# A change to a kernel

A Trainium2 kernel in Tile for eight cores. Each change is traced through the code before it is run; then its result is given, and at the end why.

## The inputs

From the reference program:

~~~python
D_MODEL = 1024
BATCH = 1
SEQ = 512
DEPTH = 2
CONV_WIDTH = 512
CONV_KSIZE = 3
ATTN_HEADS = 8
HEAD_DIM = 64
ATTN_WIDTH = ATTN_HEADS * HEAD_DIM
IDX_HEADS = 8
IDX_DIM = 64
INDEX_TOPK = 256
Q_BLOCK = 128
ROPE_THETA = 10000.0
POOL_WINDOWS = (2, 4, 8, 16)
POOL_GROUPS = 4
POOL_WIDTH = 512
POOL_GROUP_DIM = POOL_WIDTH // POOL_GROUPS
N_BRANCHES = 3
RMS_EPS = 1e-6
IN_SPLITS = (CONV_WIDTH, CONV_WIDTH, CONV_WIDTH, CONV_WIDTH,
             ATTN_WIDTH, ATTN_WIDTH, ATTN_WIDTH, ATTN_WIDTH,
             IDX_HEADS * IDX_DIM, IDX_DIM, IDX_HEADS,
             POOL_WIDTH, POOL_WIDTH,
             N_BRANCHES * D_MODEL)
IN_WIDTH = 4 * CONV_WIDTH + 4 * ATTN_WIDTH + IDX_HEADS * IDX_DIM + IDX_DIM + IDX_HEADS + 2 * POOL_WIDTH + N_BRANCHES * D_MODEL
kernel_name = "hybrid_gated_conv_dsa_pool_trunk"
_drawn_inputs = setup_float32
def setup_float32(seed: int = 0) -> dict:
    key = jax.random.key(0)
    ks = jax.random.split(key, 13)
    f32 = jnp.float32
    L = DEPTH
    return {
        "x": jax.random.normal(ks[0], (BATCH, SEQ, D_MODEL), f32),
        "norm_g": 1.0 + 0.1 * jax.random.normal(ks[1], (L, D_MODEL), f32),
        "w_in": jax.random.normal(ks[2], (L, D_MODEL, IN_WIDTH), f32) * D_MODEL ** -0.5,
        "conv_w": jax.random.normal(ks[3], (L, CONV_KSIZE, CONV_WIDTH), f32) * CONV_KSIZE ** -0.5,
        "w_out_conv": jax.random.normal(ks[4], (L, CONV_WIDTH, D_MODEL), f32) * CONV_WIDTH ** -0.5,
        "q_norm_g": 1.0 + 0.1 * jax.random.normal(ks[5], (L, HEAD_DIM), f32),
        "k_norm_g": 1.0 + 0.1 * jax.random.normal(ks[6], (L, HEAD_DIM), f32),
        "w_out_attn": jax.random.normal(ks[7], (L, ATTN_WIDTH, D_MODEL), f32) * ATTN_WIDTH ** -0.5,
        "pool_w": jax.random.normal(ks[8], (L, POOL_GROUPS, POOL_GROUP_DIM, POOL_GROUP_DIM), f32) * POOL_GROUP_DIM ** -0.5,
        "pool_scale": 1.0 + 0.1 * jax.random.normal(ks[9], (L, POOL_WIDTH), f32),
        "w_out_pool": jax.random.normal(ks[10], (L, POOL_WIDTH, D_MODEL), f32) * POOL_WIDTH ** -0.5,
        "w_o": jax.random.normal(ks[11], (L, D_MODEL, D_MODEL), f32) * D_MODEL ** -0.5,
    }
def setup_float32(seed=0):
    import zlib
    import numpy as np
    out = dict(_drawn_inputs(seed))
    spreads = {}
    factors = {'q_norm_g': 6.33, 'k_norm_g': 7.092}
    for name, (base, spread) in spreads.items():
        noise = np.random.default_rng([zlib.crc32(name.encode()), seed]).standard_normal(out[name].shape)
        drawn = base * np.exp(spread * noise) if base else spread * noise
        out[name] = __import__('jax').numpy.asarray(drawn.astype(out[name].dtype))
    for name, factor in factors.items():
        out[name] = (out[name] * factor).astype(out[name].dtype)
    return out
def setup_inputs():
    return {k: jnp.asarray(v).astype(jnp.bfloat16) for k, v in setup_float32(0).items()}
~~~

## The kernel

This version passes the check below. Parts that the changes do not touch are left out, as marked.

~~~python
from contextlib import nullcontext
import math
import numpy as np
import ml_dtypes
from concourse import mybir
import concourse.bass as bass
from concourse.libnrt import CoreAddress, logical_to_physical_core_id, get_dma_mask_from_physical as mask
A = mybir.AluOpType
F = mybir.ActivationFunctionType
X = mybir.AxisListType
bf = mybir.dt.bfloat16
f16 = mybir.dt.float16
f32 = mybir.dt.float32
f8 = mybir.dt.float16
G = [list(range(8))]
NEG = -1e30
def input_shard_spec():
    return {"x": (None, ("core_a", "core_b", "hbm"), None)}
def _tables():
    inv = 1.0 / (10000.0 ** (np.arange(0, 64, 2, dtype=np.float32) / np.float32(64)))
    ang = np.arange(512, dtype=np.float32)[:, None] * inv[None, :].astype(np.float32)
    c, s = np.cos(ang).T, np.sin(ang).T
    C = np.concatenate([c, c, c, c], 0).astype(np.float32)
    S = np.concatenate([-s, s, -s, s], 0).astype(np.float32)
# ... lines 25 to 45 left out
def kernel(tc, ins, outs):
# ... lines 47 to 55 left out
    with tc.sbuf_pool(name="cst", bufs=1) as K, tc.sbuf_pool(name="wts", bufs=1) as W, \
            tc.sbuf_pool(name="act", bufs=1) as P, tc.sbuf_pool(name="tmp", bufs=1) as T, \
            tc.psum_pool(name="psc", bufs=4) as QS, tc.psum_pool(name="ppj", bufs=4) as QP:
        def ld(shape, src, dt, name, pool=K):
            t = pool.tile(shape, dt, name=name)
            nc.sync.dma_start(out=t[:], in_=src)
            return t
        def exchange(dst, src, stream, behind=None, **pat):
            slots = 20 if not opened else 1
            opened.append(stream)
            with (tc.issue_after(behind.ins) if behind is not None else nullcontext()), tc.collective(replica_groups=G, shared_outs=[dst], sems=slots, stream=f"{stream}{len(opened)}") as cc:
                r = cc.sems[-1]
                inc = cc.remote_dma_broadcast_einops(dst, src, remote_sem=r, **pat)
                trig.append(cc.triggers[-1])
                return cc.wait_inc(r, inc, acquire=[dst])
        mhalf = K.tile([128, 8], f32, name="mhalf")
        nc.vector.memset(mhalf[:], -0.5)
        warmed = T.tile([128, 1], f32, name="warmed")
        nc.scalar.activation(out=warmed[:], in_=mhalf[:, 0:1], func=F.Square)
        hh = P.tile([128, 8, 64], f16, name="hh")
        nc.vector.memset(hh[:], 0.0)
        ones = K.tile([128, 1], f32, name="ones")
        nc.vector.memset(ones[:], 1.0)
        idb = K.tile([128, 128], bf, name="idb")
        nc.scalar.dma_start(out=idb[:], in_=dident[:, :])
        x_own = ld([64, 1024], ins["x"][0], bf, "x_own")
        stg0 = K.tile([16, 128], bf, name="stg0")
        nc.scalar.dma_start(out=stg0[:], in_=ins["norm_g"][:, :].rearrange("l (k p) -> (l k) p", p=128))
        pid_act = nc.scalar.partition_id()
        tb = K.tile([128, 384], f32, name="tb")
        nc.scalar.dma_start(out=tb[:], in_=dcore[bass.ds(pid_act, 1)].rearrange("a p f -> (a p) f"))
        Co, So, cmask = tb[:, 0:64], tb[:, 64:128], tb[:, 128:384]
        idt = K.tile([128, 128], f32, name="idt")
        nc.gpsimd.tensor_copy(idt[:], idb[:])
        permt = K.tile([128, 128], f32, name="permt")
        hv2 = lambda z: z.rearrange("p (g h d) -> p g h d", g=2, h=2)
        nc.gpsimd.tensor_copy(hv2(permt[:]), hv2(idt[:])[:, :, ::-1, :])
        selt = K.tile([128, 2, 64], f16, name="selt")
        stg = K.tile([32, 128], bf, name="stg")
        nc.vector.memset(stg[:], 0.0)
        gnb = K.tile([128, 2, 2, 64], bf, name="gnb")
        chain = []
        opened = []
        trig = []
        gate = [None]
        deep = [3]
        def stream(dst, src):
            depth = deep[0]
            d = nc.sync.dma_start(out=dst, in_=src)
            if len(chain) >= depth:
                after(d, chain[-depth])
            if gate[0] is not None:
                after(d, gate[0])
                gate[0] = None
            chain.append(d)
        def after(d, e):
            tc.add_manual_dep(d.ins, e.ins.name, mybir.DependencyInfo(mybir.DependencyClass.Sync, mybir.DependencyReason.DATA), reason="pace")
# ... lines 113 to 115 left out
        def load(l, *names):
            w, wi = wl[l], w_in[l]
            def piece(t, lo, start, n, k0=0, k1=8):
                src = wi[:, k0:k1, start:start + n] if isinstance(start, int) else wi[:, k0:k1, bass.ds(start, n)]
                stream(t[:, k0:k1, lo:lo + n], src)
            for nm in names:
                if nm == "idx":
                    w["ikw"] = W.tile([128, 8, 72], bf, name=f"wikw{l}")
                    w["idx"] = W.tile([128, 8, 512], bf, name=f"widx{l}", tag="widxA" if l == 0 else "widxB")
                    w["ikr"] = W.tile([128, 8, 2, 64], bf, name=f"wikr{l}", tag="wikr")
                    piece(w["ikw"], 0, 4608, 72)
                    for k in range(0, 8, 2):
                        piece(w["idx"], 0, 4096, 512, k, k + 2)
                elif nm in ("kq", "cA", "cB", "ag"):
                    w[nm] = W.tile([128, 8, 128], bf, name=f"w{nm}{l}")
                    for i, c in enumerate({"kq": (2560, 2048), "cA": (512, 0), "cB": (1024, 1536), "ag": (3584, 5192)}[nm]):
                        piece(w[nm], 64 * i, pid * 64 + c, 64)
                elif nm == "uv":
                    w["uv"] = W.tile([128, 8, 192], bf, name=f"wuv{l}")
                    piece(w["uv"], 0, grp * 128 + 4680, 128)
                elif nm == "v":
                    piece(w["uv"], 128, pid * 64 + 3072, 64)
                elif nm == "mg":
                    w["mg"] = W.tile([128, 8, 384], bf, name=f"wmg{l}")
                    for k in (0, 4):
                        piece(w["mg"], 0, pid * 384 + 5704, 384, k, k + 4)
                elif nm == "pw":
                    w["pw"] = W.tile([128, 64], bf, name=f"wpw{l}")
                    stream(w["pw"][:], ins["pool_w"][l, bass.ds(grp, 1), :, bass.ds(half * 64, 64)].rearrange("g c d -> (g c) d"))
                else:
                    key = {"oc": "w_out_conv", "op": "w_out_pool", "oa": "w_out_attn"}.get(nm, "w_o")
                    lo, hi = {"wo": (0, l), "wo2": (l, 7), "wo3": (7, 8)}.get(nm, (0, 4))
                    if key == "w_o":
                        src = ins[key][l].rearrange("(k p) n -> p k n", p=128)
                    else:
                        src = ins[key][l].rearrange("(p k) n -> p k n", k=4)
                    if lo == 0:
                        w[nm] = W.tile([128, 8 if nm == "wo" else 4, 1024], bf, name=f"w{nm}")
                    for k in range(lo, hi):
                        stream(w[nm[:2]][:, k], src[:, k])
        def rotate(l):
            eng = nc.gpsimd
            src, dst = wl[l]["ikw"][:, :, 0:64], wl[l]["ikr"]
            eng.tensor_copy(dst[:, :, 0, :], src)
            eng.tensor_copy(dst[:, :, 1, :].rearrange("p k (h d) -> p k h d", h=2), src.rearrange("p k (h d) -> p k h d", h=2)[:, :, ::-1, :])
# ... lines 161 to 163 left out
        ropet = K.tile([128, 2, 4, 64], f32, name="ropet")
        bandt = K.tile([128, 272], f16, name="bandt")
        def small_tables():
            stream(ropet[:], drope[:, :, :, :])
            for i, key in enumerate(("k_norm_g", "q_norm_g")):
                nc.sync.dma_start(out=gnb[:, :, i, :], in_=ins[key][:, :].unsqueeze(0).to_broadcast([128, 2, 64]))
            nc.sync.dma_start(out=stg[18:24, 0:64], in_=ins["conv_w"][:, :, bass.ds(pid * 64, 64)].rearrange("l j c -> (l j) c"))
            nc.sync.dma_start(out=stg[24:26, 64:128], in_=ins["pool_scale"][:, bass.ds(pid * 64, 64)])
            nc.sync.dma_start(out=bandt[:], in_=dband[bass.ds(pid, 1)].rearrange("a p f -> (a p) f"))
        jt = QS.tile([128, 512], f32, name="sc")
        def keep(n, pt):
            for _ in range(n):
                nc.tensor.matmul(pt[:], hh[:, 0:2, :].rearrange("p a b -> p (a b)"), hh[:].rearrange("p a b -> p (a b)"), start=True, stop=True)
        fl = lambda z: z.rearrange("p a b -> p (a b)")
        keep(6, jt)
        gt = K.tile([128, 32], f32, name="gt")
        xT = K.tile([128, 8, 64], f32, name="xT0")
        rotate(0)
        id16 = K.tile([128, 128], f16, name="id16")
        id2 = K.tile([128, 128], f32, name="id2")
        idh = K.tile([128, 128], f16, name="idh")
        def idents():
            nc.gpsimd.tensor_scalar(out=id16[:], in0=idt[:], scalar1=0.5, scalar2=None, op0=A.mult)
            nc.gpsimd.tensor_scalar(out=id2[:], in0=idt[:], scalar1=2.0, scalar2=None, op0=A.mult)
            for a in range(2):
                nc.gpsimd.tensor_scalar(out=selt[:, a, :], in0=idt[:, 64 * a:64 * a + 64], scalar1=1024.0, scalar2=None, op0=A.mult)
            nc.gpsimd.tensor_copy(idh[:], idt[:])
        def tables0():
            pg2 = QP.tile([128, 32], bf, name="pj")
            nc.tensor.transpose(pg2[:], stg[:], idb[0:32, 0:32])
            nc.scalar.activation(out=gt[:, 16:32], in_=pg2[:, 16:32], func=F.Copy, scale=0.5)
            for i in range(6):
                nc.scalar.activation(out=cdiag[:, i, :], in_=idt[0:64, 0:64], func=F.Copy, scale=gt[0:64, 18 + i:19 + i])
        def tables(l):
            nc.gpsimd.tensor_scalar(out=gnb[:, l, 1, :], in0=gnb[:, l, 1, :], scalar1=0.125, scalar2=None, op0=A.mult)
            for i in range(2):
                nc.gpsimd.tensor_tensor(out=rg[:, l, 0, :, i, :], in0=ropet[:, 0], in1=gnb[:, l, i, :].unsqueeze(1).to_broadcast([128, 4, 64]), op=A.mult)
                gr = gnb[:, l, i, :].rearrange("p (h d) -> p h d", h=2)[:, ::-1, :]
                nc.gpsimd.tensor_tensor(out=rg[:, l, 1, :, i, :].rearrange("p b (h d) -> p b h d", h=2), in0=ropet[:, 1].rearrange("p b (h d) -> p b h d", h=2), in1=gr.unsqueeze(1).to_broadcast([128, 4, 2, 32]), op=A.mult)
        rg = K.tile([128, 2, 2, 4, 2, 64], f32, name="rg")
        cdiag = K.tile([64, 6, 64], f16, name="cdiag")
        def layer(l, xT):
            w = wl[l]
            last = l == 1
            xg = T.tile([128, 8, 64], f32, name="xg", tag="f", bufs=6)
            xh = P.tile([128, 8, 64], f16, name="xh")
            xl = P.tile([128, 8, 64], f16, name="xl")
            hs = [slice(0, 4), slice(4, 8)]
            gl = gt[:, l * 8:l * 8 + 8]
            jt2 = QS.tile([128, 512], f32, name="sc")
            if not last:
                pg = QP.tile([128, 16], bf, name="pj")
                nc.tensor.transpose(pg[:], stg0[:], idb[0:16, 0:16])
                nc.vector.tensor_copy(gt[:, 0:16], pg[:])
                px = QP.tile([128, 8, 64], bf, name="pj")
                for k in range(8):
                    nc.tensor.transpose(px[:, k, :], x_own[:, k * 128:(k + 1) * 128], idb[0:64, 0:64])
            ssum = T.tile([64, 1], f32, name="ssum")
            if last:
                sq = T.tile([128, 8, 64], f32, name="sq", tag="f", bufs=6)
                pst = QP.tile([64, 1], f32, name="pj")
                for h in hs:
                    nc.scalar.activation(out=sq[:, h], in_=xT[:, h], func=F.Square)
                keep(2, jt2)
                for k in range(8):
                    nc.tensor.matmul(pst[:], sq[:, k, :], ones[:], start=k == 0, stop=k == 7)
            else:
                pst = ssum
                sq = T.tile([64, 1024], bf, name="sq", tag="f", bufs=6)
                nc.scalar.activation(out=sq[:], in_=x_own[:], func=F.Square, accum_out=ssum[:])
            ms = T.tile([64, 1], f32, name="ms")
            rs = T.tile([64, 1], f32, name="rs")
            def rstd():
                nc.vector.tensor_scalar(out=ms[:], in0=pst[:], scalar1=1.0 / 1024, scalar2=1e-6, op0=A.mult, op1=A.add)
                nc.gpsimd.tensor_tensor(out=rs[:], in0=ms[:], in1=mhalf[0:64, 0:1], op=A.pow)
            for h in hs:
                nc.vector.tensor_tensor(out=xg[:, h], in0=(xT if last else px)[:, h], in1=gl[:, h].unsqueeze(2).to_broadcast([128, 4, 64]), op=A.mult)
            for h in hs:
                nc.scalar.copy(out=xh[:, h], in_=xg[:, h])
            if not last:
                nc.scalar.copy(out=xT[:], in_=px[:])
                rstd()
            for h in hs:
                nc.vector.tensor_tensor(out=xl[:, h], in0=xg[:, h], in1=xh[:, h], op=A.subtract)
            if last:
                rstd()
            if not last:
                keep(3, jt2)
            wx = w["idx"]
            pik = QP.tile([128, 64], f32, name="pj")
            for n, hx in enumerate((xh, xl)):
                for k in range(8):
                    nc.tensor.matmul(pik[:], w["ikr"][:, k].rearrange("p a d -> p (a d)"), hx[:, k, :], start=n + k == 0, stop=n + k == 8)
            k1 = T.tile([64, 64], f32, name="k1")
            nc.vector.tensor_tensor(out=k1[:], in0=pik[0:64, :], in1=Co[0:64, :], op=A.mult)
            k2 = T.tile([64, 64], f32, name="k2")
            nc.vector.tensor_tensor(out=k2[:], in0=pik[64:128, :], in1=So[64:128, :], op=A.mult)
            nc.vector.tensor_tensor(out=k1[:], in0=k1[:], in1=k2[:], op=A.add)
            pis = [QS.tile([128, 2, 64], f32, name="sc") for _ in range(2)]
            p32 = T.tile([128, 4, 64], f32, name="p32")
            piw = QP.tile([128, 8], f32, name="pj")
            prs = QP.tile([128, 64], f32, name="pj")
            def iproj(ks, j2):
                for k in ks:
                    for j in range(2):
                        for n, hx in enumerate((xh, xl)):
                            c = (2 * j2 + j) * 128
                            nc.tensor.matmul(pis[j2][:, j, :], wx[:, k, c:c + 128], hx[:, k, :], start=k + j + n == 0, stop=k + j + n == 9)
            def iweights():
                for par in range(2):
                    for n, hx in enumerate((xh, xl)):
                        for k in range(8):
                            nc.tensor.matmul(piw[64 * par:64 * par + 64, :], hx[:, k, :], w["ikw"][:, k, 64:72], start=n + k == 0, stop=n + k == 8)
            if last:
                iproj(range(4), 0)
            nc.tensor.matmul(prs[:], rs[:].to_broadcast([64, 128]), idt[0:64, 0:64], start=True, stop=True)
            if last:
                iproj(range(4, 8), 0)
                iproj(range(8), 1)
            else:
                for k in (0, 2, 4):
                    for j2 in range(2):
# ... lines 286 to 288 left out
            k3 = T.tile([128, 64], f32, name="k3")
            for a in range(2):
                nc.vector.tensor_tensor(out=k3[64 * a:64 * a + 64, :], in0=k1[:], in1=prs[64 * a:64 * a + 64, :], op=A.mult)
            ikx = P.tile([128, 2, 64], f16, name="ikx")
            nc.vector.tensor_copy(ikx[:, 0, :], k3[:])
            nc.vector.tensor_tensor(out=ikx[:, 1, :], in0=k3[:], in1=ikx[:, 0, :], op=A.subtract)
            IK = P.tile([128, 2, 8, 64], f16, name="IK")
            exchange(IK[:], ikx[:], "ik", repeat="R p c t -> S p c R t")
            gate[0] = nc.vector.tensor_tensor(out=hh[:], in0=xg[:], in1=prs[:].unsqueeze(1).to_broadcast([128, 8, 64]), op=A.mult)
            hT = P.tile([128, 8, 8, 64], f16, name="hT", tag="hT")
            exchange(hT[:], hh[:], "h", repeat="R p k t -> S p k R t")
            if last:
                deep[0] = 6
                load(1, "v", "ag", "pw", "cA", "cB", "mg", "oc", "op", "oa", "wo")
            else:
                deep[0] = 5
                load(0, "uv", "v", "pw")
                small_tables()
                load(0, "ag", "cA", "cB", "mg", "oc", "op", "oa", "wo")
                deep[0] = 3
            hTf = hT[:].rearrange("p k r t -> p k (r t)")
            if last:
                with tc.issue_after(trig[-1].ins):
                    nc.gpsimd.memset(OX, 0.0)
            if not last:
                with tc.issue_after(trig[-1].ins):
                    idents()
                    tables(0)
            t1 = T.tile([128, 4, 64], f32, name="t1")
            t2 = T.tile([128, 4, 64], f32, name="t2")
            iqx = P.tile([128, 2, 4, 64], f16, name="iqx")
            iwa = P.tile([128, 8], f32, name="iwa")
            def fold_t():
                pt = QP.tile([128, 8, 128], bf, name="pj")
                for k in range(8):
                    nc.tensor.transpose(pt[:, k, :], w["uv"][:, k, 0:128], idb[:])
                return pt
            def fold_c(pt):
                wuT = T.tile([128, 8, 128], bf, name="wuT", tag="f", bufs=6)
                for h in range(2):
                    nc.scalar.copy(out=wuT[:, 4 * h:4 * h + 4], in_=pt[:, 4 * h:4 * h + 4])
                return wuT
            bc = lambda z: z[:].unsqueeze(1).to_broadcast([128, 2, 64])
            js = [slice(0, 2), slice(2, 4)]
            prots = [QS.tile([128, 2, 64], f32, name="sc") for _ in range(2)]
            for hf, jj in enumerate(js):
                nc.scalar.copy(out=p32[:, jj], in_=pis[hf][:])
                nc.tensor.matmul(fl(prots[hf][:]), permt[:], fl(p32[:, jj]), start=True, stop=True)
            iweights()
            nc.scalar.copy(out=iwa[:], in_=piw[:])
            V = lambda o, a, b, op: nc.vector.tensor_tensor(out=o, in0=a, in1=b, op=op)
            ja, jb = js
            V(t1[:, ja], p32[:, ja], bc(Co), A.mult)
            V(t2[:, ja], prots[0][:], bc(So), A.mult)
            V(t1[:, jb], p32[:, jb], bc(Co), A.mult)
            V(iqx[:, 0, ja], t1[:, ja], t2[:, ja], A.add)
            V(t2[:, jb], prots[1][:], bc(So), A.mult)
            V(t1[:, ja], t1[:, ja], iqx[:, 0, ja], A.subtract)
            V(iqx[:, 0, jb], t1[:, jb], t2[:, jb], A.add)
            V(iqx[:, 1, ja], t1[:, ja], t2[:, ja], A.add)
            V(t1[:, jb], t1[:, jb], iqx[:, 0, jb], A.subtract)
            V(iqx[:, 1, jb], t1[:, jb], t2[:, jb], A.add)
            accs = [cmask, None]
            for h in range(8):
                j, r0 = h // 2, 64 * (h % 2)
                ps = QS.tile([128, 256], f32, name="sc")
                for n, (a, b) in enumerate(((0, 0), (1, 0), (0, 1))):
                    for g in range(2):
                        nc.tensor.matmul(ps[64 * g:64 * g + 64, :], iqx[r0:r0 + 64, a, j, :], IK[r0:r0 + 64, b, 4 * g:4 * g + 4].rearrange("p r t -> p (r t)"), start=n == 0, stop=n == 2)
                rl = T.tile([128, 256], f32, name="rl", bufs=3)
                nc.scalar.activation(out=rl[:], in_=ps[:], func=F.Relu)
                nacc = T.tile([128, 256], f32, name=f"acc{h % 2}", bufs=2)
                if accs[h % 2] is None:
                    nc.vector.tensor_scalar(out=nacc[:], in0=rl[:], scalar1=iwa[:, h:h + 1], scalar2=None, op0=A.mult)
                else:
                    nc.vector.scalar_tensor_tensor(out=nacc[:], in0=rl[:], scalar=iwa[:, h:h + 1], in1=accs[h % 2][:], op0=A.mult, op1=A.add)
                accs[h % 2] = nacc
                if last and h == 4:
                    put = fold_t()
            sco = P.tile([128, 256], f32, name="sco")
            nc.vector.tensor_tensor(out=sco[:], in0=accs[0][:], in1=accs[1][:], op=A.add)
            wk = T.tile([128, 256], f32, name="wk")
            top = T.tile([128, 128], f32, name="top")
# ... lines 372 to 377 left out
            mx = T.tile([128, 128], f32, name="mx")
            for a in range(2):
                nc.vector.scalar_tensor_tensor(out=mx[64 * a:64 * a + 64, :], in0=top[0:64, :], scalar=-1e29, in1=top[64:128, ::-1], op0=A.max, op1=A.max)
            thr = T.tile([128, 1], f32, name="thr")
            nc.vector.tensor_reduce(out=thr[:], in_=mx[:], axis=X.X, op=A.min)
            mb = P.tile([128, 256], f16, name="mb")
            mbi = nc.vector.tensor_scalar(out=mb[:], in0=sco[:], scalar1=thr[:], scalar2=-28672.0, op0=A.is_lt, op1=A.mult)
            def proj(nm, c0=0, ks=range(8), pt=None):
                if pt is None:
                    pt = QP.tile([128, 512], f32, name="pj")
                for k in ks:
                    nc.tensor.matmul(pt[:], w[nm][:, k, c0:c0 + 128], hTf[:, k, :], start=k == 0, stop=k == 7)
                return pt
            pk = QP.tile([128, 4, 2, 64], f32, name="pj")
            for i in range(4):
                for k in range(8):
                    nc.tensor.matmul(fl(pk[:, i]), hTf[:, k, 128 * i:128 * i + 128], w["kq"][:, k, :], start=k == 0, stop=k == 7)
            kqs = T.tile([128, 4, 2, 64], f32, name="kqs", tag="f", bufs=6)
            nc.scalar.copy(out=kqs[:], in_=pk[:])
            mss = T.tile([128, 4, 2], f32, name="mss")
            junk = T.tile([128, 64], f32, name="junk")
            wuT = fold_c(put if last else fold_t())
            wpp = W.tile([128, 8, 64], f16, name="wpp")
            vus = [P.tile([128, 4, 64], f16, name=f"vu{a}") for a in range(2)]
            def vu(a):
                pv = QP.tile([128, 4, 64], f32, name="pj")
                for i in range(4):
                    for k in range(8):
                        nc.tensor.matmul(pv[:, i, :], hTf[:, k, 128 * i:128 * i + 128], wpp[:, k, :] if a else w["uv"][:, k, 128:192], start=k == 0, stop=k == 7)
                nc.scalar.copy(out=vus[a][:], in_=pv[:])
            vu(0)
            pwp = QP.tile([128, 8, 64], f32, name="pj")
            for k in range(8):
                nc.tensor.matmul(pwp[:, k, :], wuT[:, k, :], w["pw"][:], start=True, stop=True)
            nc.scalar.copy(out=wpp[:], in_=pwp[:])
            for i in range(4):
                for b in range(2):
                    nc.scalar.activation(out=junk[:], in_=kqs[:, i, b, :], func=F.Square, accum_out=mss[:, i, b:b + 1])
            pa = proj("ag")
            ms2 = T.tile([128, 4, 2], f32, name="ms2")
            nc.gpsimd.tensor_scalar(out=ms2[:], in0=mss[:], scalar1=1.0 / 64, scalar2=1e-6, op0=A.mult, op1=A.add)
            rss = T.tile([128, 4, 2], f32, name="rss")
            nc.gpsimd.tensor_tensor(out=fl(rss[:]), in0=fl(ms2[:]), in1=mhalf[:], op=A.pow)
            u1 = T.tile([128, 4, 2, 64], f32, name="u1", tag="f", bufs=6)
            nc.gpsimd.tensor_tensor(out=u1[:], in0=kqs[:], in1=rg[:, l, 0], op=A.mult)
            u2 = T.tile([128, 4, 2, 64], f32, name="u2", tag="f", bufs=6)
# ... lines 424 to 427 left out
            kqx = T.tile([128, 4, 5, 64], f16, name="kqx")
            ta = T.tile([128, 512], f16, name="ta")
            nc.scalar.activation(out=ta[:], in_=pa[:], func=F.Tanh, scale=0.5)
            pas = T.tile([128, 512], f16, name="pas")
# ... lines 432 to 438 left out
            pm = QP.tile([128, 512], f32, name="pj")
# ... lines 440 to 443 left out
            pms = T.tile([128, 512], f16, name="pms")
# ... lines 445 to 448 left out
            sg = T.tile([128, 512], f16, name="sg")
            nc.gpsimd.tensor_tensor(out=sg[:], in0=ta[:], in1=pas[:], op=A.mult)
            yc = P.tile([128, 512], f16, name="yc")
            yci = nc.gpsimd.tensor_tensor(out=yc[64:128, :], in0=pms[64:128, :], in1=sg[64:128, :], op=A.mult)
            YC = P.tile([128, 4, 64], f16, name="YC")
            exchange(YC[:], yc[64:128, :], "yc", behind=yci, rearrange="R (b k) (S t) -> S (R b) k t", sizes={"b": 16})
            cA = T.tile([128, 512], f32, name="cA", tag="f", bufs=6)
            nc.scalar.copy(out=cA[:], in_=pA[:])
            mgs = [P.tile([128, 512], f16, name=f"mg{b}") for b in range(3)]
            def mgt(b, pt):
                nc.scalar.activation(out=mgs[b][:], in_=pt[:], func=F.Tanh, scale=0.5)
            pmg0 = proj("mg", 0)
            pkT = QP.tile([128, 2, 512], f16, name="pj")
            pkL = QP.tile([64, 512], f16, name="pj")
# ... lines 463 to 467 left out
            kqT = P.tile([128, 2, 512], f16, name="kqT")
            klT = P.tile([64, 512], f16, name="klT")
            cB = T.tile([128, 512], f32, name="cB", tag="f", bufs=6)
            nc.scalar.copy(out=cB[:], in_=pB[:])
            tg = T.tile([128, 512], f16, name="tg")
# ... lines 473 to 477 left out
            z = T.tile([128, 514], f16, name="z")
            nc.gpsimd.memset(z[:, 0:2], 0.0)
            nc.gpsimd.tensor_tensor(out=z[:, 2:514], in0=cA[:], in1=cB[:], op=A.mult)
            gb = T.tile([64, 512], f16, name="gb")
            gbi = nc.gpsimd.tensor_tensor(out=gb[:], in0=tg[64:128, :], in1=z[64:128, 2:514], op=A.mult)
            MG = P.tile([128, 8, 3, 64], f16, name="MG")
            MGq = MG[:].rearrange("p r j t -> p (r j t)")
            def mgx(b, behind):
                exchange(MG[:, :, b, :], mgs[b][:], f"mg{b}", behind=behind, rearrange="R p (S t) -> S p R t")
            MB = P.tile([128, 8, 256], f16, name="MB")
# ... lines 488 to 492 left out
            pc = QP.tile([64, 512], f32, name="pj")
            for j in range(3):
                nc.tensor.matmul(pc[:], cdiag[:, 3 * l + j, :], z[0:64, j:j + 512], start=j == 0, stop=j == 2)
            pcs = T.tile([64, 512], f16, name="pcs")
            nc.scalar.copy(out=pcs[:], in_=pc[:])
            ya = P.tile([64, 512], f16, name="ya")
# ... lines 499 to 502 left out
            YA = P.tile([128, 4, 64], f16, name="YA")
# ... lines 504 to 507 left out
            for i in order:
                n = 128 * (i + 1)
                pss[i] = QS.tile([128, 512], f32, name="sc")
                nc.tensor.matmul(pss[i][:, 0:n], kqT[:, 1, 128 * i:128 * i + 128], kqT[:, 0, 0:n], start=True, stop=False)
            for i in order:
                n = 128 * (i + 1)
                nc.tensor.matmul(pss[i][:, 0:n], kqT[0:64, 1, 128 * i:128 * i + 128], klT[:, 0:n], start=False, stop=False)
            pmg1 = QP.tile([128, 512], f32, name="pj")
            fill = iter(range(8))
            def mg1(n):
                for _ in range(n):
                    k = next(fill)
                    nc.tensor.matmul(pmg1[:], w["mg"][:, k, 128:256], hTf[:, k, :], start=k == 0, stop=k == 7)
            pre = 2 if last else 0
            mg1(pre)
            for i in order:
                n = 128 * (i + 1)
                for par in range(2):
                    for a in range((n + 255) // 256):
                        c1 = min(256, n - 256 * a)
                        nc.tensor.matmul(pss[i][64 * par:64 * par + 64, 256 * a:256 * a + c1], selt[:, a, :], MB[:, 2 * i + par, 0:c1], start=False, stop=256 * (a + 1) >= n)
            mgt(2, pmg2)
            mgx(2, yai)
            nms, pes, rsums, ptl, pTs = {}, {}, {}, {}, {}
            def amax(i):
                n = 128 * (i + 1)
                nms[i] = T.tile([128, 1], f32, name="nm", bufs=4)
                nc.vector.tensor_reduce(out=nms[i][:], in_=pss[i][:, 0:n], axis=X.X, op=A.max, negate=True)
                pes[i] = T.tile([128, n], f16, name=f"pe{i}")
                rsums[i] = T.tile([128, 1], f32, name="rsum", bufs=4)
                nc.scalar.activation(out=pes[i][:], in_=pss[i][:, 0:n], func=F.Exp, bias=nms[i][:], scale=1.0, accum_out=rsums[i][:])
            def adiag(i):
                ri = T.tile([128, 1], f32, name="ri", bufs=4)
                nc.vector.reciprocal(ri[:], rsums[i][:])
                dg = T.tile([128, 128], f16, name="dg", bufs=4)
                nc.vector.tensor_scalar(out=dg[:], in0=id16[:], scalar1=ri[:], scalar2=None, op0=A.mult)
                pt = QP.tile([128, 4, 128], f32, name="pj") if i > 1 else QS.tile([128, 4, 128], f32, name="sc")
                ptl[i] = pt[:, 0:i + 1]
                for k in range(i + 1):
                    nc.tensor.matmul(ptl[i][:, k, :], pes[i][:, 128 * k:128 * k + 128], dg[:], start=True, stop=True)
            yo = P.tile([64, 512], f16, name="yo")
            def apv(i):
                c = slice(128 * i, 128 * i + 128)
                pv = QS.tile([64, 128], f32, name="sc")
                for k in range(i + 1):
                    nc.tensor.matmul(pv[:], vus[0][:, k, :], pTs[i][:, k, :], start=k == 0, stop=k == i)
                return nc.vector.tensor_tensor(out=yo[:, c], in0=pv[:], in1=sg[0:64, c], op=A.mult)
            def oproj(wt, y, d0, n):
                po = QP.tile([128, n, 64], f32, name="pj")
                for d in range(n):
                    for k in range(4):
                        nc.tensor.matmul(po[:, d, :], wt[:, k, 128 * (d0 + d):128 * (d0 + d) + 128], y[:, k, :], start=k == 0, stop=k == 3)
                return po
            def gated(b, po, mm, c):
                nc.vector.scalar_tensor_tensor(out=mm[:, c], in0=MGq[:, 512 * b:512 * b + 512][:, c], scalar=1.0, in1=fl(po[:]), op0=A.add, op1=A.mult)
            def tcopy(i, copy=nc.scalar.copy):
                pTs[i] = T.tile([128, i + 1, 128], f16, name=f"pT{i}")
                copy(out=pTs[i][:], in_=ptl[i])
            for i in order:
                amax(i)
            mg1(6 - pre)
            pos2 = [oproj(w["op"], YC, 0, 4)] if last else []
            adiag(3)
            mg1(1)
            adiag(2)
            mg1(1)
            tcopy(3)
            adiag(1)
# ... lines 576 to 583 left out
            YB = P.tile([128, 4, 64], f16, name="YB")
            exchange(YB[:], yo[:], "yb", rearrange="R (b k) (S t) -> S (R b) k t", sizes={"b": 16})
            load(l, "wo3")
            if not last:
                load(1, "idx", "kq", "uv")
                with tc.issue_after(trig[-1].ins):
                    rotate(1)
            mms = [T.tile([128, 512], f16, name=f"mm{b}", tag="f", bufs=6) for b in range(3)]
            mer = T.tile([128, 512], f16, name="mac", tag="f", bufs=6)
            mrg = T.tile([128, 8, 64], f16, name="mrg", tag="pooled")
            cs = [slice(0, 256), slice(256, 512)]
            for hf, c in enumerate(cs):
                gated(2, pos2[hf] if hf < len(pos2) else oproj(w["op"], YC, 4 * hf, 4), mms[2], c)
            pos = [oproj(w["oc"], YA, 4 * hf, 4) for hf in range(2)]
            for hf, c in enumerate(cs):
                gated(0, pos[hf], mms[0], c)
            pos = [oproj(w["oa"], YB, 4 * hf, 4) for hf in range(2)]
            def merge(out_t, a, b, c):
                nc.vector.tensor_tensor(out=out_t[:, c], in0=a[:, c], in1=b[:, c], op=A.add)
            mrgf = fl(mrg[:])
            merge(mer, mms[0], mms[2], cs[0])
            gated(1, pos[0], mms[1], cs[0])
            merge(mer, mms[0], mms[2], cs[1])
            merge(mrgf, mms[1], mer, cs[0])
            gated(1, pos[1], mms[1], cs[1])
            merge(mrgf, mms[1], mer, cs[1])
            if not last:
                xn = K.tile([128, 8, 64], f32, name="xT1")
                pws = [QP.tile([128, 4, 64], f32, name="pj") for _ in range(2)]
                for kh in range(2):
                    for dh in range(2):
                        for k in range(4 * kh, 4 * kh + 4):
                            for d in range(4):
                                nc.tensor.matmul(pws[dh][:, d, :], w["wo"][:, k, 512 * dh + 128 * d:512 * dh + 128 * d + 128], mrg[:, k, :], start=k + d == 0, stop=k + d == 10)
                for dh in range(2):
                    nc.vector.scalar_tensor_tensor(out=xn[:, 4 * dh:4 * dh + 4], in0=pws[dh][:], scalar=0.5, in1=xT[:, 4 * dh:4 * dh + 4], op0=A.mult, op1=A.add)
                return xn
            pws = []
            for g in range(2):
                pw = QP.tile([128, 256], f32, name="pj")
                pws.append(pw)
                for hf in range(2):
                    for k in range(2):
                        nc.tensor.matmul(pw[64 * hf:64 * hf + 64, 128 * k:128 * k + 128], xT[:, 4 * hf + 2 * g + k, :], id2[:], start=k == 0, stop=False)
            xo = P.tile([128, 2, 256], bf, name="xo")
            for g in range(2):
                for k in range(8):
                    for hf in range(2):
                        c = 512 * hf + 256 * g
                        nc.tensor.matmul(pws[g][64 * hf:64 * hf + 64, :], mrg[:, k, :], w["wo"][:, k, c:c + 256], start=False, stop=k == 7)
                nc.scalar.activation(out=xo[:, g], in_=pws[g][:], func=F.Copy, scale=0.5)
            return xo
        def finish(xo):
            with tc.collective(replica_groups=G, shared_outs=[OX[:, :, 1:8]], sems=2, stream="out") as cc:
                for arm in tc.SwitchCoreId([ET.Pool], n=128):
                    rank = arm.logical % 8
                    if not rank:
                        cc.wait_entry_barrier(synchronizes=[])
                        total = 0
                        for r in range(1, 8):
                            total += mask(phys(arm, r), phys(arm, 0)).bit_count()
                        for g in range(2):
                            cc.wait_inc(cc.sems[g], total, acquire=[OX[:, g, 1:8]])
                        continue
                    to = phys(arm, 0)
                    pa = CoreAddress.from_physical(to)
                    for g in range(2):
                        cc.remote_dma(OX[:, g, rank, :], xo[:, g], remote_sem=cc.sems[g], pid=pa.pnc, routing_id=pa.rid, dma_engine_mask=mask(phys(arm, rank), to))
            ov = out[0].rearrange("(r t) (h c) -> h t r c", t=64, h=2)
            for g in range(2):
                nc.vector.tensor_copy(OX[:, g, 0, :], xo[:, g])
            for g in range(2):
                for hf in range(2):
                    nc.sync.dma_start(out=ov[hf][:, :, 256 * g:256 * g + 256], in_=OX[64 * hf:64 * hf + 64, g])
        def phys(arm, r):
            return logical_to_physical_core_id(arm.logical - arm.logical % 8 + r, arm.node_id_4)
        ET = mybir.EngineType
        with tc.manual_schedule(engines={ET.PE, ET.DVE, ET.Activation, ET.SP}):
            x1 = layer(0, xT)
            OXt = W.tile([128, 8, 512], bf, name="OX", tag="widxA")
            OX = OXt[:].rearrange("p a b -> p (a b)").rearrange("p (g r c) -> p g r c", g=2, r=8)
            xo = layer(1, x1)
        finish(xo)
~~~

## The check

Each version is built for the chip and then run in the instruction-level simulator with its race detector on. The run must end, and the outputs must be finite and agree with the reference within bounds. A version can fail by a data race, a semaphore race, a deadlock, NaN or inf, wrong values, a read of memory that it has not written, or a refusal by the build. The simulator fills memory that was never written with NaN and refuses most reads of bytes that still belong to an earlier tile. Tile gives a tile its slot at its first write; tiles of one tag take their slots in the order in which the code first writes them, while other ready work may be reordered; a deadlock over slots is found when the kernel is built.

## Change 1, to the kernel above

~~~diff
--- before.py
+++ after.py
@@ -78,7 +78,8 @@
         nc.vector.memset(ones[:], 1.0)
         idb = K.tile([128, 128], bf, name="idb")
         nc.scalar.dma_start(out=idb[:], in_=dident[:, :])
-        x_own = ld([64, 1024], ins["x"][0], bf, "x_own")
+        x_own = K.tile([64, 1024], bf, name="x_own", tag="xown")
+        nc.sync.dma_start(out=x_own[:], in_=ins["x"][0])
         stg0 = K.tile([16, 128], bf, name="stg0")
         nc.scalar.dma_start(out=stg0[:], in_=ins["norm_g"][:, :].rearrange("l (k p) -> (l k) p", p=128))
         pid_act = nc.scalar.partition_id()
@@ -202,7 +203,7 @@
                 nc.gpsimd.tensor_tensor(out=rg[:, l, 1, :, i, :].rearrange("p b (h d) -> p b h d", h=2), in0=ropet[:, 1].rearrange("p b (h d) -> p b h d", h=2), in1=gr.unsqueeze(1).to_broadcast([128, 4, 2, 32]), op=A.mult)
         rg = K.tile([128, 2, 2, 4, 2, 64], f32, name="rg")
         cdiag = K.tile([64, 6, 64], f16, name="cdiag")
-        def layer(l, xT):
+        def layer(l, xT, update):
             w = wl[l]
             last = l == 1
             xg = T.tile([128, 8, 64], f32, name="xg", tag="f", bufs=6)
@@ -222,9 +223,10 @@
             if last:
                 sq = T.tile([128, 8, 64], f32, name="sq", tag="f", bufs=6)
                 pst = QP.tile([64, 1], f32, name="pj")
-                for h in hs:
-                    nc.scalar.activation(out=sq[:, h], in_=xT[:, h], func=F.Square)
-                keep(2, jt2)
+                xtok = K.tile([128, 2, 256], f32, name="xtok", tag="xown")
+                nc.gpsimd.memset(xtok[64:128], 0.0)
+                for k in range(4):
+                    nc.tensor.matmul(jt2[0:64, 128 * k:128 * k + 128], xT[:, k, :], idt[:], start=True, stop=True)
                 for k in range(8):
                     nc.tensor.matmul(pst[:], sq[:, k, :], ones[:], start=k == 0, stop=k == 7)
             else:
@@ -236,10 +238,18 @@
             def rstd():
                 nc.vector.tensor_scalar(out=ms[:], in0=pst[:], scalar1=1.0 / 1024, scalar2=1e-6, op0=A.mult, op1=A.add)
                 nc.gpsimd.tensor_tensor(out=rs[:], in0=ms[:], in1=mhalf[0:64, 0:1], op=A.pow)
-            for h in hs:
+            for n, h in enumerate(hs):
+                if last:
+                    update(n)
+                    nc.scalar.activation(out=sq[:, h], in_=xT[:, h], func=F.Square)
                 nc.vector.tensor_tensor(out=xg[:, h], in0=(xT if last else px)[:, h], in1=gl[:, h].unsqueeze(2).to_broadcast([128, 4, 64]), op=A.mult)
-            for h in hs:
-                nc.scalar.copy(out=xh[:, h], in_=xg[:, h])
+                if last:
+                    nc.scalar.copy(out=xh[:, h], in_=xg[:, h])
+            if last:
+                nc.scalar.copy(out=xtok[0:64], in_=jt2[0:64, :].rearrange("p (g c) -> p g c", g=2))
+            else:
+                for h in hs:
+                    nc.scalar.copy(out=xh[:, h], in_=xg[:, h])
             if not last:
                 nc.scalar.copy(out=xT[:], in_=px[:])
                 rstd()
@@ -269,8 +279,8 @@
                         for n, hx in enumerate((xh, xl)):
                             c = (2 * j2 + j) * 128
                             nc.tensor.matmul(pis[j2][:, j, :], wx[:, k, c:c + 128], hx[:, k, :], start=k + j + n == 0, stop=k + j + n == 9)
-            def iweights():
-                for par in range(2):
+            def iweights(par):
+                if True:
                     for n, hx in enumerate((xh, xl)):
                         for k in range(8):
                             nc.tensor.matmul(piw[64 * par:64 * par + 64, :], hx[:, k, :], w["ikw"][:, k, 64:72], start=n + k == 0, stop=n + k == 8)
@@ -307,9 +317,6 @@
                 load(0, "ag", "cA", "cB", "mg", "oc", "op", "oa", "wo")
                 deep[0] = 3
             hTf = hT[:].rearrange("p k r t -> p k (r t)")
-            if last:
-                with tc.issue_after(trig[-1].ins):
-                    nc.gpsimd.memset(OX, 0.0)
             if not last:
                 with tc.issue_after(trig[-1].ins):
                     idents()
@@ -318,9 +325,8 @@
             t2 = T.tile([128, 4, 64], f32, name="t2")
             iqx = P.tile([128, 2, 4, 64], f16, name="iqx")
             iwa = P.tile([128, 8], f32, name="iwa")
-            def fold_t():
-                pt = QP.tile([128, 8, 128], bf, name="pj")
-                for k in range(8):
+            def fold_t(ks, pt):
+                for k in ks:
                     nc.tensor.transpose(pt[:, k, :], w["uv"][:, k, 0:128], idb[:])
                 return pt
             def fold_c(pt):
@@ -334,21 +340,25 @@
             for hf, jj in enumerate(js):
                 nc.scalar.copy(out=p32[:, jj], in_=pis[hf][:])
                 nc.tensor.matmul(fl(prots[hf][:]), permt[:], fl(p32[:, jj]), start=True, stop=True)
-            iweights()
+                iweights(hf)
             nc.scalar.copy(out=iwa[:], in_=piw[:])
             V = lambda o, a, b, op: nc.vector.tensor_tensor(out=o, in0=a, in1=b, op=op)
             ja, jb = js
             V(t1[:, ja], p32[:, ja], bc(Co), A.mult)
             V(t2[:, ja], prots[0][:], bc(So), A.mult)
-            V(t1[:, jb], p32[:, jb], bc(Co), A.mult)
+            if last:
+                iqi = nc.gpsimd.tensor_tensor(out=t1[:, jb], in0=p32[:, jb], in1=bc(Co), op=A.mult)
+            else:
+                V(t1[:, jb], p32[:, jb], bc(Co), A.mult)
             V(iqx[:, 0, ja], t1[:, ja], t2[:, ja], A.add)
+            V(t1[:, ja], t1[:, ja], iqx[:, 0, ja], A.subtract)
             V(t2[:, jb], prots[1][:], bc(So), A.mult)
-            V(t1[:, ja], t1[:, ja], iqx[:, 0, ja], A.subtract)
+            V(iqx[:, 1, ja], t1[:, ja], t2[:, ja], A.add)
             V(iqx[:, 0, jb], t1[:, jb], t2[:, jb], A.add)
-            V(iqx[:, 1, ja], t1[:, ja], t2[:, ja], A.add)
             V(t1[:, jb], t1[:, jb], iqx[:, 0, jb], A.subtract)
             V(iqx[:, 1, jb], t1[:, jb], t2[:, jb], A.add)
             accs = [cmask, None]
+            put = QP.tile([128, 8, 128], bf, name="pj") if last else None
             for h in range(8):
                 j, r0 = h // 2, 64 * (h % 2)
                 ps = QS.tile([128, 256], f32, name="sc")
@@ -363,8 +373,11 @@
                 else:
                     nc.vector.scalar_tensor_tensor(out=nacc[:], in0=rl[:], scalar=iwa[:, h:h + 1], in1=accs[h % 2][:], op0=A.mult, op1=A.add)
                 accs[h % 2] = nacc
-                if last and h == 4:
-                    put = fold_t()
+                if last and h in (4, 6):
+                    fold_t(range(2 * h - 8, 2 * h - 4), put)
+                if last and h == 0:
+                    with tc.issue_after(iqi.ins):
+                        nc.gpsimd.memset(OX, 0.0)
             sco = P.tile([128, 256], f32, name="sco")
             nc.vector.tensor_tensor(out=sco[:], in0=accs[0][:], in1=accs[1][:], op=A.add)
             wk = T.tile([128, 256], f32, name="wk")
@@ -396,7 +409,7 @@
             nc.scalar.copy(out=kqs[:], in_=pk[:])
             mss = T.tile([128, 4, 2], f32, name="mss")
             junk = T.tile([128, 64], f32, name="junk")
-            wuT = fold_c(put if last else fold_t())
+            wuT = fold_c(put or fold_t(range(8), QP.tile([128, 8, 128], bf, name="pj")))
             wpp = W.tile([128, 8, 64], f16, name="wpp")
             vus = [P.tile([128, 4, 64], f16, name=f"vu{a}") for a in range(2)]
             def vu(a):
@@ -518,8 +531,6 @@
                 for _ in range(n):
                     k = next(fill)
                     nc.tensor.matmul(pmg1[:], w["mg"][:, k, 128:256], hTf[:, k, :], start=k == 0, stop=k == 7)
-            pre = 2 if last else 0
-            mg1(pre)
             for i in order:
                 n = 128 * (i + 1)
                 for par in range(2):
@@ -565,7 +576,7 @@
                 copy(out=pTs[i][:], in_=ptl[i])
             for i in order:
                 amax(i)
-            mg1(6 - pre)
+            mg1(6)
             pos2 = [oproj(w["op"], YC, 0, 4)] if last else []
             adiag(3)
             mg1(1)
@@ -594,17 +605,27 @@
             cs = [slice(0, 256), slice(256, 512)]
             for hf, c in enumerate(cs):
                 gated(2, pos2[hf] if hf < len(pos2) else oproj(w["op"], YC, 4 * hf, 4), mms[2], c)
+            def merge(out_t, a, b, c):
+                nc.vector.tensor_tensor(out=out_t[:, c], in0=a[:, c], in1=b[:, c], op=A.add)
+            def residual(k):
+                nc.tensor.matmul(pws[k // 2][64:128, 128 * (k % 2):128 * (k % 2) + 128], xT[:, 4 + k, :], id2[:], start=k % 2 == 0, stop=False)
+            mrgf = fl(mrg[:])
             pos = [oproj(w["oc"], YA, 4 * hf, 4) for hf in range(2)]
+            if last:
+                pws = [QS.tile([128, 256], f32, name="sc") for _ in range(2)]
+                residual(0)
+                residual(1)
             for hf, c in enumerate(cs):
                 gated(0, pos[hf], mms[0], c)
+                if not hf:
+                    merge(mer, mms[0], mms[2], c)
             pos = [oproj(w["oa"], YB, 4 * hf, 4) for hf in range(2)]
-            def merge(out_t, a, b, c):
-                nc.vector.tensor_tensor(out=out_t[:, c], in0=a[:, c], in1=b[:, c], op=A.add)
-            mrgf = fl(mrg[:])
-            merge(mer, mms[0], mms[2], cs[0])
+            if last:
+                residual(2)
+                residual(3)
             gated(1, pos[0], mms[1], cs[0])
+            merge(mrgf, mms[1], mer, cs[0])
             merge(mer, mms[0], mms[2], cs[1])
-            merge(mrgf, mms[1], mer, cs[0])
             gated(1, pos[1], mms[1], cs[1])
             merge(mrgf, mms[1], mer, cs[1])
             if not last:
@@ -615,23 +636,16 @@
                         for k in range(4 * kh, 4 * kh + 4):
                             for d in range(4):
                                 nc.tensor.matmul(pws[dh][:, d, :], w["wo"][:, k, 512 * dh + 128 * d:512 * dh + 128 * d + 128], mrg[:, k, :], start=k + d == 0, stop=k + d == 10)
-                for dh in range(2):
+                def update(dh):
                     nc.vector.scalar_tensor_tensor(out=xn[:, 4 * dh:4 * dh + 4], in0=pws[dh][:], scalar=0.5, in1=xT[:, 4 * dh:4 * dh + 4], op0=A.mult, op1=A.add)
-                return xn
-            pws = []
-            for g in range(2):
-                pw = QP.tile([128, 256], f32, name="pj")
-                pws.append(pw)
-                for hf in range(2):
-                    for k in range(2):
-                        nc.tensor.matmul(pw[64 * hf:64 * hf + 64, 128 * k:128 * k + 128], xT[:, 4 * hf + 2 * g + k, :], id2[:], start=k == 0, stop=False)
+                return xn, update
             xo = P.tile([128, 2, 256], bf, name="xo")
             for g in range(2):
                 for k in range(8):
                     for hf in range(2):
                         c = 512 * hf + 256 * g
-                        nc.tensor.matmul(pws[g][64 * hf:64 * hf + 64, :], mrg[:, k, :], w["wo"][:, k, c:c + 256], start=False, stop=k == 7)
-                nc.scalar.activation(out=xo[:, g], in_=pws[g][:], func=F.Copy, scale=0.5)
+                        nc.tensor.matmul(pws[g][64 * hf:64 * hf + 64, :], mrg[:, k, :], w["wo"][:, k, c:c + 256], start=hf + k == 0, stop=k == 7)
+                nc.vector.scalar_tensor_tensor(out=xo[:, g], in0=pws[g][:], scalar=0.5, in1=xtok[:, g], op0=A.mult, op1=A.add)
             return xo
         def finish(xo):
             with tc.collective(replica_groups=G, shared_outs=[OX[:, :, 1:8]], sems=2, stream="out") as cc:
@@ -659,8 +673,8 @@
             return logical_to_physical_core_id(arm.logical - arm.logical % 8 + r, arm.node_id_4)
         ET = mybir.EngineType
         with tc.manual_schedule(engines={ET.PE, ET.DVE, ET.Activation, ET.SP}):
-            x1 = layer(0, xT)
+            x1, update = layer(0, xT, None)
             OXt = W.tile([128, 8, 512], bf, name="OX", tag="widxA")
             OX = OXt[:].rearrange("p a b -> p (a b)").rearrange("p (g r c) -> p g r c", g=2, r=8)
-            xo = layer(1, x1)
+            xo = layer(1, x1, update)
         finish(xo)
~~~

### Trace

1. The diff, hunk by hunk.
- `x_own` becomes an explicit `K.tile` with `tag="xown"`; the load stays on `nc.sync`.
- `layer` takes a third argument, `update`.
- In `if last:`, the two `Square` activations and `keep(2, jt2)` go. `xtok` ([128, 2, 256] f32, tag "xown"), a Pool memset of `xtok[64:128]` and four matmuls of `xT` into `jt2` come in. The eight `pst` matmuls remain below them.
- The `xg` loop gains `update(n)`, `Square` and the `xh` copy when `last`; a copy of `jt2` into `xtok[0:64]` follows.
- `iweights` is split by `par` and called inside the `hf` loop.
- The OX memset moves behind `iqi`, in the head loop at h == 0.
- `fold_t` is split over h = 4 and h = 6, into a `put` tile made before the loop.
- One `t1` multiply goes to Pool in layer 1, and the DVE sequence is reordered.
- `pre` is dropped, so `mg1(6)` runs.
- Residual matmuls go into two QS banks; the merge order changes.
- Layer 0 returns `xn, update`. The final output is `scalar_tensor_tensor` with `xtok`. The calls at the end match.

2. Tag "xown". `x_own` holds 1024 × 2 = 2048 bytes per partition, and `xtok` holds 2 × 256 × 4 = 2048. The pool K has `bufs=1`, so one slot serves both. The readers of `x_own` are the eight transposes into `px` and the `Square` into `sq`, all in layer 0. The first write of `xtok` is the memset in layer 1, after those readers in the code, and nothing reads `x_own` later. The slot passes cleanly.

3. Who writes `xT` in layer 1? The call is `xo = layer(1, x1, update)`, and `x1` is `xn = K.tile([128, 8, 64], f32, name="xT1")`. Formerly layer 0 wrote it before returning:
`for dh in range(2): nc.vector.scalar_tensor_tensor(out=xn[:, 4 * dh:4 * dh + 4], ...)`.
Now that instruction sits in `def update(dh):`, and layer 0 ends with `return xn, update` without calling it. On entry to layer 1, `xT1` therefore has no write traced at all, and its tag has no other tile.

4. Where does layer 1 first read it? In code order under `if last:`
`sq = T.tile(...)`, `pst = QP.tile(...)`, `xtok = ...`, the memset, then
`for k in range(4): nc.tensor.matmul(jt2[0:64, 128 * k:128 * k + 128], xT[:, k, :], idt[:], start=True, stop=True)`.
Trip k = 0 reads `xT[:, 0, :]`; k = 3 reads `xT[:, 3, :]`. The calls `update(0)` and `update(1)` come later, in `for n, h in enumerate(hs):`, below `ssum`, `ms`, `rs` and `def rstd()`. Is `update` called anywhere earlier? The printed uses are that loop, the definition, the return and the two calls to `layer`. None comes before the four matmuls.

5. Could the schedule put the write ahead of the read anyway? Dependencies are taken from the order in which accesses are traced. With the read traced first, the edge between the pair is write-after-read: the update waits for the matmul, not the reverse. PE and DVE are also both named in `tc.manual_schedule(engines={ET.PE, ET.DVE, ET.Activation, ET.SP})`. So no edge lets the matmul see the updated residual. The four matmuls read `xT1` before it has any content, and before its first write has given it a slot.

6. The same question for `sq`. It is a T tile with tag "f". Its former writes, `activation(out=sq[:, h], ...)`, were above the `pst` matmuls; they are now in the later loop, after `update(n)`. The lines
`for k in range(8): nc.tensor.matmul(pst[:], sq[:, k, :], ones[:], ...)`
stay where they were. So k = 0 through k = 7 read an unwritten `sq`, whose tag has six slots that earlier tiles have used. This is a second read ahead of its write, independent of the first, and `rstd()` would carry it into `rs`.

7. The remaining places, first `jt2` as a transpose. The output is [64, 128] per k: stationary `xT[:, k, :]` is [128, 64] and `idt` is [128, 128]. Four disjoint column blocks fill 512 fp32, one bank. Each is a lone matmul with `start=True`; clearing written-bits leaves data in place, as the Trainium skill's PSUM page states, so nothing is lost. Had `xT` been written, the layout g = k // 2 would match `xtok[:, g]`.

8. Residual accumulation in `pws`. `residual(0)` starts partitions 64:128 of `pws[0]`, and `residual(1)` adds columns 128:256 with start False, on cleared bits. The output loop uses `start=hf + k == 0`: hf = 0, k = 0 starts partitions 0:64, while hf = 1 never starts. Zero regions are per bank and per 32-partition quadrant on the PSUM page, so the lower start leaves the upper residual alone. For hf = 0 the residual is `xtok[0:64]`; for hf = 1, id2 gives 2x and the 0.5 scale gives x, with `xtok[64:128]` zero. The arithmetic balances.

9. `iweights(par)` writes `piw[64 * par:64 * par + 64, :]` with one start per half; the halves are different quadrants. `put` is first written at h = 4 (k 0..3) and finished at h = 6 (k 4..7), before `fold_c`. Both close.

10. `iqi` on Pool reads `p32`, in SBUF, and `Co`, in SBUF, and writes `t1`, so no PSUM operand reaches Pool. The OX memset lands behind it on the same engine; OX shares "widxA" with layer 0's index weights, whose readers finished in layer 0. The reordered DVE sequence still forms `iqx[:, 0, ja]` before subtracting it from `t1[:, ja]`. `mg1(6)` plus the visible single calls leaves the total of 8 as before, since 2 + 4 equalled 6.

11. Weighing. Steps 4 and 6 give two reads that precede their only writes in code order, and step 5 shows that no dependency turns them round. They are met at the top of layer 1 on every schedule. `xT1` comes first: a matmul operand in never-written memory, on a tile with no slot yet. If the read went through, NaN fill would spread into `xtok`; if the builder rejects or cannot place the read, the failure appears earlier, as a refusal or a stuck slot. The fault itself is a read before any write, so the forecast is a failure by a read of unwritten memory.

Verdict before the run: it reads memory that it has not written, or goes out of bounds (chance of passing: 3 in 100).

### Result

The version read memory that it had not written, or went out of bounds.

~~~text
concourse.bass_interp.WorkerFailure: Worker process crashed during simulation: 1 (exit code 1), 2 (exit code 1), 3 (exit code 1), 4 (exit code 1), 5 (exit code 1), 6 (exit code 1), 7 (exit code 1), 8 (exit code 1)
Worker 1 raised RuntimeError: Attempt to read data for sbuf tensor xT1_1112 (id: 151) accessed memory that's uninitialized
(The other workers' errors are in this exception's `raised`, and on stderr.)
~~~

## Trying a fix

Step 4 found the reported fault: `xT1_1112` is `xn`, named `xT1`, read by the first `jt2` matmul before `update(0)`. Step 6 found the same slip for `sq` and `pst`. Both matmul groups can follow the update loop, which keeps the deferred update.

~~~diff
--- before.py
+++ after.py
@@ -226,8 +226,4 @@
                 xtok = K.tile([128, 2, 256], f32, name="xtok", tag="xown")
                 nc.gpsimd.memset(xtok[64:128], 0.0)
-                for k in range(4):
-                    nc.tensor.matmul(jt2[0:64, 128 * k:128 * k + 128], xT[:, k, :], idt[:], start=True, stop=True)
-                for k in range(8):
-                    nc.tensor.matmul(pst[:], sq[:, k, :], ones[:], start=k == 0, stop=k == 7)
             else:
                 pst = ssum
@@ -247,4 +243,8 @@
                     nc.scalar.copy(out=xh[:, h], in_=xg[:, h])
             if last:
+                for k in range(4):
+                    nc.tensor.matmul(jt2[0:64, 128 * k:128 * k + 128], xT[:, k, :], idt[:], start=True, stop=True)
+                for k in range(8):
+                    nc.tensor.matmul(pst[:], sq[:, k, :], ones[:], start=k == 0, stop=k == 7)
                 nc.scalar.copy(out=xtok[0:64], in_=jt2[0:64, :].rearrange("p (g c) -> p g c", g=2))
             else:
~~~

Both halves of `xT` and `sq` are now written before the matmuls read them, and `pst` is complete before `rstd()`. The four `jt2` blocks still fill one bank before the `xtok` copy. No tile is added. Layer 0's two `pws` tiles are read before `pst` is first written, so four "pj" slots should suffice. The remaining risk is a later fault in the residual, `put` or OX changes that the crash hid; their printed arithmetic and order hold. Chance of passing: 87 in 100.

The patched version passed the check.

The run confirms that moving both matmul groups below the update loop clears the report; neither move was tested alone, and the patched version was not run on a chip. The patch cures the fault, since every operand is now written before its read is traced. It gives up no part of the change: the update stays deferred, and the `jt2` matmuls, first in the moved group, read only what `update(0)` writes.

## Why change 1 failed

An access orders itself only against accesses traced earlier, so a read traced ahead of its tile's only write gets no wait for that write. In the kernel before change 1, layer 0 wrote both halves before it returned, and both `Square` calls stood above the `pst` matmuls; the four `jt2` matmuls did not exist. A chip would be harmed too (not run): stale bytes would pass into `xtok` and `rs`.

The trace in hindsight. Steps 3 to 5 decided it, and they hold; step 6 named the second place that the patch had to mend.

Step 10 holds in its count of `mg1`: 6 plus the two printed `mg1(1)` calls is 8. Lines 576 to 583 are left out, but they can hold no further call, since `fill = iter(range(8))` is spent after eight and a ninth `next(fill)` would raise, while the kernel before the change passes.

The first result settles what step 11 left open: the build accepted the read and the simulator stopped it. No run reported the early read of `sq`. The patched version keeps the `residual`, `xtok` and tag "xown" arrangements of steps 2, 7 and 8, and passes.

To carry over. When a change defers a tile's only write into a returned function, find where that function is called and check that every reader, here `xT` by the `jt2` matmuls and `sq` by the `pst` matmuls, is traced after it.
